# A change to a kernel

A Trainium2 kernel in raw Bass. Each change is traced through the code before it is run; then its result is given, and at the end why.

## The inputs

From the reference program:

~~~python
D_MODEL = 1024
BATCH = 1
SEQ = 256
DEPTH = 1
DEC_BATCH = 8
DEC_SEQ = 1
PAST_LEN = 2048
PAGE_SIZE = 128
POOL_WIDTH = D_MODEL // 2
POOL_GROUPS = 4
POOL_GROUP_DIM = POOL_WIDTH // POOL_GROUPS
POOL_WINDOWS = (2, 4, 8, 16)
POOL_HIST = max(POOL_WINDOWS) - 1
MLSTM_WIDTH = D_MODEL - POOL_WIDTH
MLSTM_HEADS = 4
HEAD_DIM = MLSTM_WIDTH // MLSTM_HEADS
CHUNK = 128
MIX_WIDTH = POOL_WIDTH + MLSTM_WIDTH
IN_COLS = POOL_WIDTH + 4 * MLSTM_WIDTH + 2 * MLSTM_HEADS
N_EXPERTS = 32
TOP_K = 4
D_FF = D_MODEL
SWIGLU_ALPHA = 1.702
SWIGLU_LIMIT = 7.0
MOE_BLOCK = 128
PLE_DIM = 256
DN_ALPHA = (2 * DEPTH) ** 0.25
DN_BETA = (8 * DEPTH) ** -0.25
LN_EPS = 1e-5
F32 = jnp.float32
kernel_name = 'hybrid_pool_mlstm_moe_deepnorm_step'
_drawn_inputs = setup_inputs
def setup_inputs(seed: int = 0) -> dict:
    key = jax.random.key(seed)
    ks = jax.random.split(key, 27)
    def nrm(k, shape, s):
        return s * jax.random.normal(k, shape, F32)
    H, dh = MLSTM_HEADS, HEAD_DIM
    return {
        'x_prompt': nrm(ks[0], (BATCH, SEQ, D_MODEL), 1.0),
        'x_sample': nrm(ks[1], (DEC_BATCH, DEC_SEQ, D_MODEL), 1.0),
        'state_pool': nrm(ks[2], (DEPTH, DEC_BATCH, POOL_HIST, POOL_WIDTH), 1.0),
        'state_mlstm_C': nrm(ks[3], (DEPTH, DEC_BATCH, H, dh, dh), 0.1),
        'state_mlstm_n': nrm(ks[4], (DEPTH, DEC_BATCH, H, dh), 0.1),
        'state_mlstm_m': nrm(ks[5], (DEPTH, DEC_BATCH, H), 0.5),
        'p_prompt': nrm(ks[6], (DEPTH, BATCH, SEQ, PLE_DIM), 1.0),
        'p_sample': nrm(ks[7], (DEPTH, DEC_BATCH, DEC_SEQ, PLE_DIM), 1.0),
        'w_in': nrm(ks[8], (DEPTH, D_MODEL, IN_COLS), D_MODEL ** -0.5),
        'b_i': nrm(ks[9], (DEPTH, H), 0.1),
        'b_f': jax.random.uniform(ks[10], (DEPTH, H), F32, 3.0, 6.0),
        'w_pool': nrm(ks[11], (DEPTH, POOL_GROUPS, POOL_GROUP_DIM, POOL_GROUP_DIM), POOL_GROUP_DIM ** -0.5),
        'pool_scale': 1.0 + nrm(ks[12], (DEPTH, POOL_WIDTH), 0.1),
        'mh_g': 1.0 + nrm(ks[13], (DEPTH, MLSTM_WIDTH), 0.1),
        'w_out': nrm(ks[14], (DEPTH, MIX_WIDTH, D_MODEL), DN_BETA * MIX_WIDTH ** -0.5),
        'ln1_g': 1.0 + nrm(ks[15], (DEPTH, D_MODEL), 0.1),
        'ln1_b': nrm(ks[16], (DEPTH, D_MODEL), 0.02),
        'w_router': nrm(ks[17], (DEPTH, D_MODEL, N_EXPERTS), D_MODEL ** -0.5),
        'b_router': nrm(ks[18], (DEPTH, N_EXPERTS), 0.01),
        'w_mlp1': nrm(ks[19], (DEPTH, N_EXPERTS, D_MODEL, 2 * D_FF), D_MODEL ** -0.5),
        'b_mlp1': nrm(ks[20], (DEPTH, N_EXPERTS, 2 * D_FF), 0.02),
        'w_mlp2': nrm(ks[21], (DEPTH, N_EXPERTS, D_FF, D_MODEL), DN_BETA * D_FF ** -0.5),
        'b_mlp2': nrm(ks[22], (DEPTH, N_EXPERTS, D_MODEL), 0.02),
        'ln2_g': 1.0 + nrm(ks[23], (DEPTH, D_MODEL), 0.1),
        'ln2_b': nrm(ks[24], (DEPTH, D_MODEL), 0.02),
        'w_ple': nrm(ks[25], (DEPTH, PLE_DIM, D_MODEL), DN_BETA * PLE_DIM ** -0.5),
        'w_ple_gate': nrm(ks[26], (DEPTH, D_MODEL, D_MODEL), D_MODEL ** -0.5),
    }
def setup_inputs(seed=0):
    import zlib
    import numpy as np
    out = dict(_drawn_inputs(seed))
    spreads = {}
    factors = {'b_router': 3.347, 'b_mlp1': 8.0, 'b_mlp2': 6.29, 'ln2_b': 2.974}
    for name, (base, spread) in spreads.items():
        noise = np.random.default_rng([zlib.crc32(name.encode()), seed]).standard_normal(out[name].shape)
        drawn = base * np.exp(spread * noise) if base else spread * noise
        out[name] = __import__('jax').numpy.asarray(drawn.astype(out[name].dtype))
    for name, factor in factors.items():
        out[name] = (out[name] * factor).astype(out[name].dtype)
    return out
~~~

## The kernel

This version passes the check below. Parts that the changes do not touch are left out, as marked.

~~~python
from contextlib import ExitStack
import numpy as np
import concourse.bass as bass
from concourse import mybir
F32 = mybir.dt.float32
BF16 = mybir.dt.bfloat16
I32 = mybir.dt.int32
U32 = mybir.dt.uint32
ALU = mybir.AluOpType
ACT = mybir.ActivationFunctionType
AX = mybir.AxisListType
P = 128
D = 1024
KD = D // P
# ... lines 15 to 20 left out
WIDE = HD + 1
HIST = 15
WINDOWS = (2, 4, 8, 16)
STATES = SAMPLES * HEADS
EXPERTS = 32
TOPK = 4
FF = 1024
PLE = 256
BLOCK = 64
PASSES = -(-TOK // BLOCK)
STEP = 4
TABLE = PASSES * EXPERTS + 2 * STEP
GTABLE = TABLE + 1
FAR = 16384.0
ALPHA = 2.0 ** 0.25
EPS = 1e-5
LIMIT = 7.0
SIG = 1.702
SLOTS = 16
SLOT = 2048
UNITS = 12
FIRST = 4
COLUMNS_IN = (0, 512, 1024, 1536, 2048)
T_U, T_Q, T_K, T_V, T_O = range(0, 20, 4)
TILES = 20
ORDER = (0, 2, 1)
C_ID, C_CAUSAL, C_BEFORE, C_ONES, C_SLOT = 0, 128, 256, 384, 512
C_EXP = C_SLOT + BLOCK
C_HIST = C_EXP + EXPERTS
C_CNT = C_HIST + 4 * SAMPLES
C_LIM = C_CNT + 4 * 16
C_BLK = C_LIM + 4
C_EPS = C_BLK + PASSES
C_SEL = C_EPS + 1
C_HEAD = C_SEL + TABLE
C_KIND = C_HEAD + STATES
C_PLACE = C_KIND + 2
C_END = C_PLACE + TABLE
def constants():
    t = np.zeros((P, C_END), np.float32)
    p = np.arange(P)
    t[:, C_ID:C_ID + P] = np.eye(P)
    t[:, C_CAUSAL:C_CAUSAL + P] = p[:, None] <= p[None, :]
    t[:, C_BEFORE:C_BEFORE + P] = p[:, None] < p[None, :]
    t[:, C_ONES:C_ONES + P] = 1.0
    t[:, C_SLOT:C_SLOT + BLOCK] = np.arange(BLOCK)[None, :]
    t[:, C_EXP:C_EXP + EXPERTS] = np.arange(EXPERTS)
    for g, w in enumerate(WINDOWS):
        for b in range(SAMPLES):
            t[b * HIST + HIST + 1 - w:(b + 1) * HIST, C_HIST + g * SAMPLES + b] = 1.0
        t[:, C_CNT + 16 * g:C_CNT + 16 * g + 16] = w / np.minimum(np.arange(16) + 1, w)
    t[:, C_LIM:C_LIM + 4] = BLOCK * np.arange(1, 5)
    t[:, C_BLK:C_BLK + PASSES] = -BLOCK * np.arange(PASSES)
    t[:, C_EPS] = EPS
    t[:, C_SEL:C_SEL + TABLE] = p[:, None] % EXPERTS == np.arange(TABLE)[None, :] % EXPERTS
    t[3 * EXPERTS:, C_SEL:C_SEL + TABLE] = 0.0
    t[:, C_HEAD:C_HEAD + STATES] = p[:, None] % HEADS == np.arange(STATES)[None, :] % HEADS
    t[:, C_KIND:C_KIND + 2] = p[:, None] // HEADS == np.arange(2)[None, :]
    t[:, C_PLACE:C_PLACE + TABLE] = (p % BLOCK)[:, None] + BLOCK * (np.arange(TABLE) // EXPERTS)[None, :]
    return t
def build(nc, consts, x_prompt, x_sample, state_pool, state_C, state_n, state_m, p_prompt, p_sample,
          w_in, b_i, b_f, w_pool, pool_scale, mh_g, w_out, ln1_g, ln1_b, w_router, b_router,
          w_mlp1, b_mlp1, w_mlp2, b_mlp2, ln2_g, ln2_b, w_ple, w_ple_gate,
          y_prompt, y_sample, pool_prompt, C_prompt, n_prompt, m_prompt,
          pool_sample, C_sample, n_sample, m_sample):
    with ExitStack() as ctx:
        def sb(name, shape, dt=F32):
            return ctx.enter_context(nc.sbuf_tensor(name, shape, dt))
        sems = {}
        def sem(name):
            if name not in sems:
                sems[name] = ctx.enter_context(nc.semaphore(name))
            return sems[name]
        ctx.enter_context(nc.allow_non_contiguous_dma(reason="gate columns and small states"))
        ring = sb("ring", [P, SLOTS, SLOT])
        cst = sb("cst", [P, C_END])
        xreg = sb("xreg", [P, 3 * D + 8])
        lnreg = sb("lnreg", [P, 2 * D + 8])
        proj = sb("proj", [P, TILES, TOK])
        xT = sb("xT", [P, KD, TOK])
# ... lines 101 to 106 stand in the diff
        bias_parts = sb("bias_parts", [3 * EXPERTS, 3 * FF], BF16)
        window = sb("window", [P, 2, 16 + SEQ])
        small = sb("small", [P, 160])
        srow = sb("srow", [STATES, 7, HD])
        scol = sb("scol", [P, 4, STATES])
        stat = sb("stat", [P, 64])
        bank = [ctx.enter_context(nc.psum_tensor(f"bank{b}", [P, 512], F32)) for b in range(8)]
        def wide(main, at, lo, hi):
            if hi <= 3:
                return main[:, 0:3 * WIDE].rearrange("p (h d) -> p h d", h=3)[:, lo:hi]
            return bank[3][:, at:at + WIDE].unsqueeze(1)
        V0, M0, V1 = 0, WIDE, 2 * WIDE
        I1, M1 = V0, M0
        HEAD_SETS = ((0, 3), (3, 4))
        logits_bank = {0: bank[4], 2: bank[0], 1: bank[1]}
        TURNED = {0: ((bank[6], 0), (bank[7], 0)), 2: ((bank[1], 256),), 1: ((bank[6], 0), (bank[7], 0))}
        ident = cst[:, C_ID:C_ID + P]
        ones = cst[:, C_ONES:C_ONES + P]
        eps = cst[:, C_EPS:C_EPS + 1]
        xtok = xreg[:, 0:3 * D].rearrange("p (c d) -> p c d", c=3)
        ktok = xreg[:, 0:1024].rearrange("p (c h d) -> p c h d", c=2, h=HEADS)
        vtok = xreg[:, 1024:2056].rearrange("p (c h d) -> p c h d", c=2, h=HEADS)
        decayed = xreg[:, 2056:3080].rearrange("p (c h t) -> p c h t", c=2, h=HEADS)
        hout = lnreg[:, 0:1024].rearrange("p (c h t) -> p c h t", c=2, h=HEADS)
        vweighted = lnreg[:, 1024:1540].rearrange("p (h d) -> p h d", h=HEADS)
        CT = lnreg[:, 1540:2056].rearrange("p (h d) -> p h d", h=HEADS)
        softp = lnreg[0:HEADS, 0:256]
        logf = lnreg[0:HEADS, 256:512]
        cumf = lnreg[0:HEADS, 512:768]
        runmax = lnreg[0:HEADS, 768:1024]
        rows = lnreg[0:HEADS, 1024:1024 + 7 * P].rearrange("h (q t) -> h q t", q=7)
        ROW_G, ROW_EMT, ROW_WK, ROW_SC = 0, 2, 4, 6
        maxdiag = [xreg[32 * c:32 * c + HEADS, 2056 + 512 * c:2568 + 512 * c].rearrange("p (h t) -> p h t", h=HEADS)
                   for c in range(2)]
        gates = sb("gates", [2 * HEADS, TOK])
        gcol = small[:, 0:28]
        dec_b = small[:, 28:32]
        nout = small[0:HEADS, 36:37]
        m1 = small[0:HEADS, 37:38]
        m2 = small[0:HEADS, 38:39]
        nlast = small[0:HEADS, 39:41]
        ddiag = small[0:HEADS, 41:45]
        mhg = small[:, 45:49]
        pscale = small[:, 49:53]
        gbias = small[0:2 * HEADS, 53:54]
        histsum = small[:, 94:126]
        den = small[:, 86:90]
        den2 = small[:, 90:94]
        brout = sb("brout", [1, EXPERTS])
        row_terms = cst[:, C_BEFORE:C_BEFORE + 2 * EXPERTS]
        stack4 = cst[:, C_BEFORE + 2 * EXPERTS:C_BEFORE + 3 * EXPERTS]
        before16 = sb("before16", [P, P], BF16)[:, :]
        ones16 = sb("ones16", [P, P], BF16)[:, :]
        mask = sb("mask", [P, 3, EXPERTS], BF16)[:, :, :]
        wbeta = hist_mix[:, 512:768].rearrange("p (k e) -> p k e", k=KD)
        ncol_out = sb("ncol_out", [HEADS, HD])
        s_gate = stat[0:STATES, 0:2]
        s_col = [stat[0:STATES, 2 + i:3 + i] for i in range(14)]
        (S_M0, S_LF, S_INTER, S_M, S_NM, S_DW, S_SC, S_EMT, S_QK, S_NQ, S_DEN, S_R, S_T, S_RSTD) = range(14)
        s_bn = stat[0:STATES, 16:22]
        s_mv = stat[0:STATES, 22:24]
        h_bn = sb("h_bn", [P, HEADS, 6])
        h_mv = stat[:, 30:38].rearrange("p (h m) -> p h m", h=HEADS)
        h_rstd = stat[:, 38:42]
        ln_bn = stat[:, 42:54]
        row_bn = [ln_bn, h_bn[:, 0:2, :].rearrange("p h s -> p (h s)"), h_bn[:, 2:4, :].rearrange("p h s -> p (h s)")]
        row_mv = [stat[:, 30 + 2 * c:32 + 2 * c] for c in range(3)]
        row_rstd = [stat[:, 38 + c:39 + c] for c in range(3)]
        ln2_cols = small[:, 126:142].rearrange("p (s k) -> p s k", s=2)
        ln1_cols = small[:, 142:158].rearrange("p (s k) -> p s k", s=2)
        ln1_shift = [stat[:, 58 + c:59 + c] for c in range(3)]
        sdiag = scol[0:STATES, 3, :]
        scq = sb("scq", [P, STATES])[:, :]
        ln1_rows_of_pairs = sb("ln1_rows_of_pairs", [P, 2, KD])[:, :, :]
        s_spread = small[0:2 * HEADS, 54:86]
        ukeep = sb("ukeep", [P, 4, HIST + SAMPLES])
        urow = sb("urow", [HIST + SAMPLES, 4 * P])
        SMALL_OUTS = 8
        Cfin = window[:, :, :].rearrange("p a t -> p (a t)")[:, 0:512].rearrange("p (h d) -> p h d", h=HEADS)
        mix2 = hist_mix[0:SAMPLES, :]
# ... lines 187 to 227 left out
        mix_flat = mixT[:, :, :].rearrange("p k n -> p (k n)")
# ... lines 229 to 241 left out
        wrout = sb("wrout", [P, KD, EXPERTS])
        x1T = xT
        total = xT[:, :, :].rearrange("p k n -> p (k n)")[:, 0:2 * D].rearrange("p (c d) -> p c d", c=2)
        x2T = ring[:, 13:15, :].rearrange("p s f -> p (s f)")[:, 0:KD * TOK].rearrange("p (k n) -> p k n", k=KD)
# ... lines 246 to 275 left out
        before = [2 if s < 4 else 1 if s < 10 else 0 for s in range(SLOTS)]
        @block.sync
        def _(sp):
# ... lines 279 to 282 left out
            def load_columns(half):
                sp.dma_start(ring[:, half, :].rearrange("p (k n) -> p k n", k=KD),
# ... lines 285 to 296 left out
            sp.wait_ge(sem("pool_chain"), 1)
            sp.dma_start(wgate[:, :, 0:2 * HEADS], w_in[0, :, 2560:2568].rearrange("(k p) n -> p k n", p=P))\
              .then_inc(sem("gate_in"), 16)
            sp.dma_start(gbias[0:HEADS, :], b_i.rearrange("o h -> h o")).then_inc(sem("gate_in"), 16)
            sp.dma_start(gbias[HEADS:2 * HEADS, :], b_f.rearrange("o h -> h o")).then_inc(sem("gate_in"), 16)
# ... lines 302 to 336 left out
            sp.wait_ge(sem("srow_ready"), 2)
            sp.dma_start(k_row, srow[:, SK, :]).then_inc(sem("qk_row"), 16)
            sp.wait_ge(sem("qk_row"), 32)
            sp.wait_ge(sem("bias_cast"), 3)
            sp.dma_start(kb, k_row.partition_broadcast(P)).then_inc(sem("kb_in"), 16)
            def load_pair(e, j, u):
                s = slot_of(UNITS * j + u)
                sp.dma_start(pair_place(s), pair_weights(e, u)).then_inc(sem(f"slot{s}"), 16)
            def load_next(n):
                load_pair(n // UNITS, n // UNITS, n % UNITS)
            for n in (0, 2):
                sp.wait_ge(sem("tile_ps"), 4 * (slot_of(n) // 2) + 4)
                load_next(n)
            sp.wait_ge(sem("scq_ready"), 1)
            load_next(8)
            sp.wait_ge(sem("mem_ps"), 2)
            for c in range(2):
                sp.dma_start(xtok[:, c, :], x_prompt[0, c * P:(c + 1) * P, :]).then_inc(sem("x_again"), 16)
            sp.dma_start(xtok[0:SAMPLES, 2, :], x_sample[:, 0, :]).then_inc(sem("x_again"), 16)
            sp.wait_ge(sem("tile_ps"), 20)
            load_next(4)
            sp.wait_ge(sem("wsum_ps"), 1)
            sp.dma_start(early_p[:, 0, :], p_prompt[0, 0, P:2 * P, :]).then_inc(sem("p_in"), 16)
            sp.dma_start(early_p[0:SAMPLES, 1, :], p_sample[0, :, 0, :]).then_inc(sem("p_in"), 16)
            sp.wait_ge(sem("Cnew_done"), 1)
            load_next(10)
            sp.wait_ge(sem("hT_ps"), 2)
            sp.dma_start(lnreg[:, 0:D], ln1_g.partition_broadcast(P).rearrange("p o d -> p (o d)"))\
              .then_inc(sem("ln1_in"), 16)
            sp.wait_ge(sem("shT_done"), 1)
            sp.dma_start(early_wple, w_ple[0].rearrange("(k p) n -> p k n", p=P)).then_inc(sem("ple_in"), 16)
            sp.wait_ge(sem("C_out"), 16)
            load_next(6)
            sp.wait_ge(sem("mix_ps"), 5)
            for n in range(12, SLOTS, 2):
                load_next(n)
            for n in range(SLOTS, UNITS * STEP, 2):
                sp.wait_ge(sem("units_used"), n - SLOTS + 2)
                load_next(n)
            def load_body(e, done):
                for n in range(0, UNITS * STEP, 2):
                    sp.wait_ge(sem("units_used"), done + (n - SLOTS + 2))
                    load_pair(e + n // UNITS, n // UNITS, n % UNITS)
            bodies = EXPERTS // STEP
            with sp.Fori(1, bodies) as i:
                load_body(i * STEP, i * (STEP * UNITS))
            sp.wait_ge(sem("passes_ready"), 1)
            npass = sp.value_load(extra[0:1, 0:1], min_val=0, max_val=PASSES - 1) + 1
            with sp.If(npass > 1):
                with sp.Fori(1, npass) as b:
                    with sp.Fori(0, bodies) as i:
                        load_body(i * STEP, b * (EXPERTS * UNITS) + i * (STEP * UNITS))
            sp.nop()
            used = npass * (EXPERTS * UNITS)
            def wait_slot(s):
                sp.wait_ge(sem("units_used"), used + ((s - FIRST) % SLOTS + 1 - SLOTS))
            wait_slot(5)
            sp.dma_start(ring[:, 5, 0:PLE], p_prompt[0, 0, 0:P, :]).then_inc(sem("p_in"), 16)
            sp.dma_start(ring[:, 4, :].rearrange("p (k n) -> p k n", k=2),
                         w_ple[0].rearrange("(k p) n -> p k n", p=P)).then_inc(sem("ple_in"), 16)
            wait_slot(7)
            for i in range(4):
                if 6 + i == 8:
                    wait_slot(9)
                sp.dma_start(ring[:, 6 + i, :].rearrange("p (k n) -> p k n", k=2),
                             w_ple_gate[0, 256 * i:256 * i + 256, :].rearrange("(k p) n -> p k n", p=P))\
                  .then_inc(sem(f"pgate_in{i}"), 16)
            for i, src in enumerate((ln2_g, ln2_b)):
                sp.dma_start(lnreg[:, D * i:D * i + D], src.partition_broadcast(P).rearrange("p o d -> p (o d)"))\
                  .then_inc(sem("ln2_in"), 16)
            for half in range(2):
                sp.wait_ge(sem("y_done"), half + 1)
                sp.dma_start(y_prompt[0, 0:P, PIECES[0][half]], final(0, P)[:, PIECES[0][half]]).then_inc(sem("y_out"), 16)
            sp.wait_ge(sem("y_done"), 3)
            sp.dma_start(y_sample[:, 0, :], final(2, SAMPLES)).then_inc(sem("y_out"), 16)
            for i, s in enumerate(PIECES[1]):
                sp.wait_ge(sem("y_done"), 4 + i)
                sp.dma_start(y_prompt[0, P:2 * P, s], final(1, P)[:, s]).then_inc(sem("y_out"), 16)
            sp.wait_ge(sem("y_out"), 96)
            sp.wait_ge(sem("C_out"), 16)
# ... lines 417 to 422 stand in the diff
                n = CHUNKS[c][1]
                if half == 0:
                    pe.wait_ge(sem(f"x_in{c}"), 16)
                for k in range(4):
                    last = pe.transpose(bank[g][:, k * P:k * P + n],
                                        xtok[0:n, c, (4 * half + k) * P:(4 * half + k + 1) * P], ident[0:n, 0:n])
                last.then_inc(sem("xT_ps"), 1)
            pe.wait_ge(sem("xT_done"), 6)
            def project(t):
                b, j = t // 4, t % 4
                if t >= 2:
                    name, count = tile_done(t - 2)
                    pe.wait_ge(sem(name), count)
                for k in range(KD):
                    if b == 0:
                        if j % 2 == 0 and k == 0:
                            pe.wait_ge(sem(f"slot{j // 2}"), 16)
                        w = ring[:, j // 2, :].rearrange("p (k n) -> p k n", k=KD)[:, k, (j % 2) * P:(j % 2 + 1) * P]
                    else:
                        s = 2 * b + k // 4
                        if j == 0 and k % 4 == 0:
                            pe.wait_ge(sem(f"slot{s}"), 16)
                        w = ring[:, s, :].rearrange("p (k n) -> p k n", k=4)[:, k % 4, j * P:(j + 1) * P]
                    last = pe.matmul(bank[t % 2][:, 0:TOK], w, xT[:, k, :], start=(k == 0), stop=(k == KD - 1))
                last.then_inc(sem("tile_ps"), 1)
            def turn_tokens(dst, first_tile, c):
                for h in range(HEADS):
                    last = pe.transpose(dst[:, h * P:(h + 1) * P], proj[:, first_tile + h, c * P:(c + 1) * P], ident)
                return last
            def pool_mix(g):
                pe.wait_ge(sem("z_ready"), g + 1)
                if g == 0:
                    pe.wait_ge(sem("pool_in"), 48)
                else:
                    pe.wait_ge(sem("pool_done"), g)
                pe.matmul(bank[7][:, 0:TOK], wpool[:, g, :], proj[:, T_U + g, :], start=True, stop=True)\
                  .then_inc(sem("pool_ps"), 1)
            def values(c, dst, at):
                for h in range(HEADS):
                    last = pe.matmul(wide(dst, at, *HEAD_SETS[h // 3])[:, h % 3, :], decayed[:, c, h, :], vtok[:, c, h, :],
                                     start=True, stop=True)
                return last
            def memory(c, dst, at):
                for h in range(HEADS):
                    last = pe.matmul(wide(dst, at, *HEAD_SETS[h // 3])[:, h % 3, :], ktok[:, c, h, :], vweighted[:, h, :],
                                     start=True, stop=True)
                return last
            def turn_heads(c):
                pe.wait_ge(sem("hn_ready"), c + 1)
                if c:
                    pe.wait_ge(sem("hT_done"), c)
                for h in range(HEADS):
                    last = pe.transpose(bank[6][:, h * P:(h + 1) * P], hout[:, c, h, :], ident)
                last.then_inc(sem("hT_ps"), 1)
            project(0)
            project(1)
            pe.wait_ge(sem("gate_in"), 48)
            for k in range(KD):
                q = k % 4
                last = pe.matmul(bank[6][32 * q:32 * q + EXPERTS, 0:TOK], wgate[:, k, :], xT[:, k, :],
                                 start=(k < 4), stop=(k >= 4))
            last.then_inc(sem("gates_ps"), 1)
            project(2)
            pe.wait_ge(sem("gates_done"), 1)
            pe.wait_ge(sem("spread_ready"), 1)
            pe.matmul(bank[6][0:2 * HEADS, 0:TOK], stack4[:, 0:2 * HEADS], gate_parts, start=True, stop=True)\
              .then_inc(sem("gates_ps"), 1)
            project(3)
            pe.wait_ge(sem("gates_done"), 2)
            pe.wait_ge(sem("spread_ready"), 2)
            pe.matmul(bank[5][0:HEADS, 0:SEQ], ident[0:2 * HEADS, HEADS:2 * HEADS], gates[:, 0:SEQ],
                      start=True, stop=True)
            pe.matmul(bank[5][0:STATES, SEQ:SEQ + 2], s_spread, cst[0:2 * HEADS, C_KIND:C_KIND + 2],
                      start=True, stop=True).then_inc(sem("gates_ps"), 1)
            pe.wait_ge(sem("hist_in"), 16)
            for g in range(4):
                last = pe.matmul(bank[7][:, g * SAMPLES:(g + 1) * SAMPLES], hist[0:SAMPLES * HIST, g * P:(g + 1) * P],
                                 cst[0:SAMPLES * HIST, C_HIST + g * SAMPLES:C_HIST + (g + 1) * SAMPLES],
                                 start=True, stop=True)
            last.then_inc(sem("hist_ps"), 1)
# ... lines 503 to 582 left out
            def mix(c, banks, ks, halves=(0, 1)):
                t0, n = CHUNKS[c]
                for half in halves:
                    for k in ks:
                        w = ring[:, k // 2, :].rearrange("p (k n) -> p k n", k=2)
                        last = pe.matmul(banks[half][0:n, :], mixT[:, k, t0:t0 + n],
                                         w[:, k % 2, half * 512:half * 512 + 512], start=(k == 0), stop=(k == KD - 1))
                    if ks[-1] == KD - 1:
                        last.then_inc(sem("mix_ps"), 1)
            def turn_rows(c, half, ready):
# ... lines 593 to 595 left out
                for k in range(4 if c < 2 else KD):
# ... lines 597 to 601 left out
            def router(c, done):
                t0, n = CHUNKS[c]
                pe.wait_ge(sem("x1T_done"), done)
                for k in range(KD):
# ... lines 606 to 628 left out
            mix(0, first, range(4, KD))
# ... lines 630 to 646 left out
            for k in range(KD):
                w = ring[:, k // 2, :].rearrange("p (k n) -> p k n", k=2)
                for q in range(4):
                    last = pe.matmul(bank[3][32 * q:32 * q + SAMPLES, 0:256], mixT[:, k, SEQ:TOK],
                                     w[:, k % 2, 256 * q:256 * q + 256], start=(k == 0), stop=(k == KD - 1))
# ... lines 652 to 655 left out
            mix(1, second, range(4, KD), (0,))
# ... lines 657 to 663 left out
            mix(1, second, range(6, KD), (1,))
# ... lines 665 to 698 left out
            def gather(n):
                for c, (_, m) in enumerate(CHUNKS):
# ... lines 701 to 730 left out
            def expert(n, j):
# ... lines 732 to 739 left out
                for k in range(KD):
# ... lines 741 to 746 left out
                    for q in range(2):
                        for t in range(2):
                            col = FF * t + 512 * q
                            last = pe.matmul(bank[q][BLOCK * t:BLOCK * (t + 1), :], xgT[:, k % 4, k // 4, :],
                                             ring[:, s, col:col + 512], start=False, stop=(k == KD - 1))
                        if k == KD - 1 and q == 0:
# ... lines 753 to 843 left out
            def gate_piece(c, i, before):
                t0, n = CHUNKS[c]
                for k in range(KD):
# ... lines 847 to 850 left out
                    last = pe.matmul(GATE_BANKS[c][i], x2T[:, k, t0:t0 + n], gate_weights(k)[:, PIECES[c][i]],
                                     start=(k == 0), stop=(k == KD - 1))
# ... lines 853 to 864 left out
            for k in range(KD):
                pe.wait_ge(sem("x2T_done"), 16 + k + 1)
                for q in range(4):
                    last = pe.matmul(GATE_BANKS[2][0][32 * q:32 * q + SAMPLES, :], x2T[:, k, SEQ:TOK],
                                     gate_weights(k)[:, 256 * q:256 * q + 256], start=(k == 0), stop=(k == KD - 1))
# ... lines 870 to 875 left out
        def _(dve):
            counts = {}
            def step(ins, name="dve_chain"):
                counts[name] = counts.get(name, 0) + 1
                ins.then_inc(sem(name), 1)
                dve.wait_ge(sem(name), counts[name])
# ... lines 882 to 1048 left out
            def mix_heads(c):
                dve.wait_ge(sem("hT_ps"), c + 1)
                dve.wait_ge(sem("tile_act"), 12)
                for h in range(HEADS):
                    ins = STT(mixT[:, 4 + h, c * P:(c + 1) * P], bank[6][:, h * P:(h + 1) * P], mhg[:, h:h + 1],
# ... lines 1054 to 1093 left out
            for h in range(HEADS):
                ins = STT(mixT[:, 4 + h, SEQ:TOK],
# ... lines 1096 to 1327 left out
        def _(act):
# ... lines 1329 to 1348 left out
            act.wait_ge(sem("gate_in"), 48)
# ... lines 1350 to 1390 left out
            def pool_group(g):
# ... lines 1392 to 1394 left out
                act.activation(mixT[:, g, :], bank[7][:, 0:TOK], ACT.Copy, scale=pscale[:, g:g + 1])\
# ... lines 1396 to 1436 left out
            def turned_rows(c, half, count):
                t0, n = CHUNKS[c]
                b, at = TURNED[c][half]
                ks, width = (4, P) if c < 2 else (KD, n)
# ... lines 1441 to 1490 left out
                    act.activation(sig[:, q, :], glu[:, q, :], ACT.Sigmoid, scale=SIG).then_inc(sem("sig_ready"), 1)
                act.wait_ge(sem("gathered"), n + 2)
                act.copy(hist_mix[:, 0:512], bank[2][:, :]).then_inc(sem("xg_copied"), 1)
                act.wait_ge(sem("aT_ps"), n + 1)
                act.copy(aT, bank[3][:, :].rearrange("p (m s) -> p m s", m=4)).then_inc(sem("aT_done"), 1)
                act.wait_ge(sem("units_used"), n * UNITS + UNITS)
                act.copy(eout, bank[4][:, :]).then_inc(sem("out_done"), 1)
            act.wait_ge(sem("gathered"), 1)
            act.copy(hist_mix[:, 0:512], bank[2][:, :]).then_inc(sem("xg_copied"), 1)
            embedded_early(1)
            act.wait_ge(sem("ple_done"), 3)
            act.nop().then_inc(sem("out_done"), 1)
            act.wait_ge(sem("gates_table"), 2)
            for q in range(1, 4):
                act.copy(gate_table[32 * q:32 * q + SAMPLES, 2, :], gate_table[0:SAMPLES, 2, :])\
                   .then_inc(sem("sample_moved"), 1)
            act.wait_ge(sem("sample_begun"), 1)
            for q in range(4):
                act.copy(sample_sum[32 * q:32 * q + SAMPLES, :].rearrange("b (h j) -> b h j", h=2),
                         sample_row.rearrange("b (h q j) -> b q h j", h=2, q=4)[:, q])\
                   .then_inc(sem("sample_moved"), 1)
            act.wait_ge(sem("passes_ready"), 1)
            npass = act.value_load(extra[0:1, 0:1], min_val=0, max_val=PASSES - 1) + 1
            with act.Fori(0, npass * EXPERTS, STEP) as n:
                for j in range(STEP):
                    expert(n + j, j)
            pT = ring[:, 5, 768:768 + 2 * P].rearrange("p (k n) -> p k n", k=2)
            act.wait_ge(sem("pT_ps"), 2)
            act.copy(pT, P_BANK.rearrange("p (k t) -> p k t", k=2)).then_inc(sem("pT_done"), 1)
            warm = stat[:, 57:58]
            act.activation(warm, eps, ACT.Sqrt)
            def last_root(i, c):
                n = CHUNKS[c][1]
                act.wait_ge(sem("row_mv"), i + 4)
                root(row_rstd[c][0:n, :], row_mv[c][0:n, 1:2], "row_rstd")
            def turned_x2(i, c, ks):
                t0, n = CHUNKS[c]
                for k in ks:
                    if k % 4 == 0:
                        act.wait_ge(sem("x2T_ps"), 2 * i + k // 4 + 1)
                    act.activation(x2T[:, k, t0:t0 + n], (bank[7], bank[4])[k // 4][:, (k % 4) * P:(k % 4) * P + n],
                                   ACT.Identity, bias=ln2_cols[:, 1, k:k + 1], scale=ln2_cols[:, 0, k:k + 1])\
                       .then_inc(sem("x2T_done"), 1)
            def embedded():
                for half in range(2):
                    act.wait_ge(sem("ple_ps"), 4 + half)
                    act.copy(ring[:, 0, 512 * half:512 * half + 512], EMBED_BANKS[0][half][:, :]).then_inc(sem("ple_done"), 1)
            def opened(c, i, count):
                act.wait_ge(sem("gate_ps"), count)
                act.activation(gate_out(c)[:, PIECES[c][i]], GATE_BANKS[c][i], ACT.Sigmoid).then_inc(sem("sig_done"), 1)
            last_root(0, 0)
            act.wait_ge(sem("ln2_cols_in"), 32)
            turned_x2(0, 0, range(4))
            last_root(1, 1)
            turned_x2(0, 0, range(4, KD))
            embedded()
            act.wait_ge(sem("comb_read"), npass * (3 * EXPERTS) + 3)
            for q in range(4):
                act.copy(sample_row.rearrange("b (h q j) -> b q h j", h=2, q=4)[:, q],
                         sample_sum[32 * q:32 * q + SAMPLES, :].rearrange("b (h j) -> b h j", h=2))\
                   .then_inc(sem("sample_moved"), 1)
            last_root(2, 2)
            turned_x2(1, 1, range(KD))
            opened(0, 0, 1)
            opened(0, 1, 2)
            turned_x2(2, 2, range(KD))
            for q in range(4):
                act.copy(ring[0:SAMPLES, 2, 256 * q:256 * q + 256], embedded_samples[32 * q:32 * q + SAMPLES, :])\
                   .then_inc(sem("ple_done"), 1)
            act.wait_ge(sem("gate_ps"), 3)
            for q in range(4):
                act.activation(gate_out(2)[0:SAMPLES, 256 * q:256 * q + 256],
                               GATE_BANKS[2][0][32 * q:32 * q + SAMPLES, :], ACT.Sigmoid).then_inc(sem("sig_done"), 1)
            for i in range(3):
                opened(1, i, 4 + i)
        @block.gpsimd
        def _(pool):
            chain = [0]
            def step(ins):
                chain[0] += 1
# ... lines 1571 to 1576 stand in the diff
                u = proj[:, T_U + g, :]
                name, count = tile_done(T_U + g)
                pool.wait_ge(sem(name), count)
                step(pool.tensor_copy(window[:, 0, 16:], u[:, 0:SEQ]))
                src, shift = 0, 1
                while shift < w:
                    step(pool.tensor_tensor(window[:, 1 - src, 16:], window[:, src, 16:],
                                            window[:, src, 16 - shift:16 + SEQ - shift], ALU.add))
                    src, shift = 1 - src, 2 * shift
                first = window[:, src, 16:32]
                step(pool.tensor_tensor(first, first, cst[:, C_CNT + 16 * g:C_CNT + 16 * g + 16], ALU.mult))
                if g == 0:
                    pool.wait_ge(sem("hist_done"), 1)
                hs = histsum[:, g * SAMPLES:(g + 1) * SAMPLES]
                step(pool.tensor_tensor(hs, hs, u[:, SEQ:TOK], ALU.add))
                step(pool.tensor_scalar(hs, hs, 1.0 / w, None, ALU.mult))
                step(pool.tensor_scalar(window[:, src, 16:], window[:, src, 16:], 1.0 / w, None, ALU.mult))
                step(pool.tensor_copy(ukeep[:, g, 0:HIST], u[:, SEQ - HIST:SEQ]))
                step(pool.tensor_copy(ukeep[:, g, HIST:HIST + SAMPLES], u[:, SEQ:TOK]))
                step(pool.tensor_tensor(u[:, SEQ:TOK], hs, u[:, SEQ:TOK], ALU.subtract))
                step(pool.tensor_tensor(u[:, 0:SEQ], window[:, src, 16:], u[:, 0:SEQ], ALU.subtract))
                pool.engine_nop().then_inc(sem("z_ready"), 1)
            def by_states(out_, in0, in1, op):
                for g in range(0, STATES, 4):
                    chain[0] += 1
                    pool.tensor_tensor(out_[:, g:g + 4, :], in0[:, g:g + 4, :], in1[:, g:g + 4, :], op)\
                        .then_inc(sem("pool_chain"), 1)
                pool.wait_ge(sem("pool_chain"), chain[0])
            pool.wait_ge(sem("cq_in"), 32)
            by_states(qb, qb, Cst, ALU.mult)
            pool.engine_nop().then_inc(sem("scq_parts"), 1)
            pool.wait_ge(sem("wrout_in"), 96)
            pool.wait_ge(sem("hist_done"), 1)
            step(pool.tensor_tensor(wbeta, wrout[:, :, :],
                                    ln1_cols[:, 1, :].unsqueeze(2).to_broadcast([P, KD, EXPERTS]), ALU.mult))
            step(pool.tensor_tensor(wrout[:, :, :], wrout[:, :, :],
                                    ln1_cols[:, 0, :].unsqueeze(2).to_broadcast([P, KD, EXPERTS]), ALU.mult))
            pool.engine_nop().then_inc(sem("wr_ready"), 1)
            pool.wait_ge(sem("sbc_done"), 1)
            by_states(Cst, Cst, scol[:, 0, :].unsqueeze(2).to_broadcast([P, STATES, HD]), ALU.mult)
            pool.wait_ge(sem("sbc_done"), 2)
            pool.wait_ge(sem("kb_in"), 16)
            by_states(kb, kb, scol[:, 1, :].unsqueeze(2).to_broadcast([P, STATES, HD]), ALU.mult)
            by_states(Cst, Cst, kb, ALU.add)
            pool.engine_nop().then_inc(sem("Cnew_done"), 1)
            pool.dma_start(C_sample[0].rearrange("b h v k -> v (b h) k"), Cst).then_inc(sem("C_out"), 16)
            pool.wait_ge(sem("cfin_done"), 3)
            pool.dma_start(pool_sample[0, :, HIST - 1, :], urow[HIST:HIST + SAMPLES, :]).then_inc(sem("small_out"), 16)
            pool.dma_start(C_prompt[0, 0].rearrange("h v k -> v h k"), Cfin).then_inc(sem("small_out"), 16)
            pool.dma_start(n_prompt[0, 0], ncol_out[:, :]).then_inc(sem("small_out"), 16)
            pool.dma_start(m_prompt[0].rearrange("b h -> h b"), m2).then_inc(sem("small_out"), 16)
            pool.wait_ge(sem("sn_ready"), 1)
            pool.dma_start(n_sample[0].rearrange("b h k -> (b h) k"), srow[:, SN, :]).then_inc(sem("small_out"), 16)
            pool.dma_start(m_sample.rearrange("o b h -> (b h) o"), s_col[S_M]).then_inc(sem("small_out"), 16)
            pool.dma_start(pool_sample[0, :, 0:HIST - 1, :], state_pool[0, :, 1:HIST, :]).then_inc(sem("small_out"), 16)
            pool.dma_start(pool_prompt[0, 0], urow[0:HIST, :]).then_inc(sem("small_out"), 16)
            step(pool.memset(gate_table, 0.0))
            step(pool.memset(gate_table[:, :, 0:1], ALPHA))
            pool.engine_nop().then_inc(sem("gates_table"), 1)
            for i, c in enumerate(ORDER):
                n = CHUNKS[c][1]
                table = gate_table[0:n, c, 1:1 + PASSES * EXPERTS].rearrange("p (b e) -> p b e", b=PASSES)
                pool.wait_ge(sem("gate4_ready"), i + 1)
                step(pool.tensor_scalar(table, weight[0:n, c, :].unsqueeze(1).to_broadcast([n, PASSES, EXPERTS]),
                                        gate_sum[0:n, c, 1:2], None, ALU.mult))
            pool.engine_nop().then_inc(sem("gates_table"), 1)
            pool.wait_ge(sem("total_ready"), 2)
            for i, src in enumerate((ln2_g, ln2_b)):
                pool.dma_start(ln2_cols[:, i, :], src[0].rearrange("(k p) -> p k", p=P)).then_inc(sem("ln2_cols_in"), 16)
INPUTS = ["x_prompt", "x_sample", "state_pool", "state_mlstm_C", "state_mlstm_n", "state_mlstm_m", "p_prompt",
          "p_sample", "w_in", "b_i", "b_f", "w_pool", "pool_scale", "mh_g", "w_out", "ln1_g", "ln1_b", "w_router",
          "b_router", "w_mlp1", "b_mlp1", "w_mlp2", "b_mlp2", "ln2_g", "ln2_b", "w_ple", "w_ple_gate"]
OUTPUTS = [(1, SEQ, D), (SAMPLES, 1, D), (1, 1, HIST, 4 * P), (1, 1, HEADS, HD, HD), (1, 1, HEADS, HD), (1, 1, HEADS),
           (1, SAMPLES, HIST, 4 * P), (1, SAMPLES, HEADS, HD, HD), (1, SAMPLES, HEADS, HD), (1, SAMPLES, HEADS)]
def kernel(**inputs):
    import concourse.bacc as bacc
    from concourse.bass_utils import run_bass_kernel_spmd
    nc = bacc.Bacc("TRN2", target_bir_lowering=False, num_devices=1, dynamic_dma_scratch_size=8192)
    arrays = {"in_consts": constants()}
    for name in INPUTS:
# ... lines 1657 to 1663 left out
~~~

## The check

Each version is built for the chip and then run in the instruction-level simulator with its race detector on. The run must end, and the outputs must be finite and agree with the reference within bounds. A version can fail by a data race, a semaphore race, a deadlock, NaN or inf, wrong values, a read of memory that it has not written, or a refusal by the build. The simulator fills memory that was never written with NaN and refuses most reads of bytes that still belong to an earlier tile. The race detector takes semaphore waits and drains, with what follows from them, as order. Queue order serves between TensorE's matmuls and transposes, except in the row-tile case below; on another engine it does not order a compute instruction's write after an earlier compute instruction's read, whatever the distance. It also counts as data races, when nothing orders them, two engines on one PSUM bank and 32-partition quadrant, reads included; two matmuls from different row tiles of one tiling mode into one bank and quadrant; and two Pool instructions in which different Q7 cores both read or both write the same 16 partitions, the cores being counted from each operand's start partition. A wait on an engine's compute instruction covers its earlier compute instructions. Most reads of SBUF or PSUM bytes last written under another tensor's name are refused, padding included.

## Change 1, to the kernel above

~~~diff
--- before.py
+++ after.py
@@ -101,6 +101,7 @@
         mixT = sb("mixT", [P, KD, TOK])
         wgate = mixT[:, :, :].rearrange("p k n -> p (k n)")[:, 0:KD * EXPERTS].rearrange("p (k n) -> p k n", k=KD)
         gate_parts = mixT[:, :, :].rearrange("p k n -> p (k n)")[:, 512:512 + TOK]
+        blank = mixT[:, :, :].rearrange("p k n -> p (k n)")[:, 1024:1024 + 2 * P]
         wpool = sb("wpool", [P, 4, P])
         hist_mix = sb("hist_mix", [P, D])
         hist = hist_mix[:, 0:4 * P]
@@ -417,6 +418,9 @@
             sp.wait_ge(sem("small_out"), 16 * SMALL_OUTS)
         @block.tensor
         def _(pe):
+            pe.wait_ge(sem("pool_chain"), 2)
+            for _ in range(4):
+                pe.matmul(bank[7][:, 0:2 * P], blank[:, 0:P], blank, start=True, stop=True)
             pe.wait_ge(sem("ident_in"), 16)
             for g in range(6):
                 c, half = g // 2, g % 2
@@ -1571,6 +1575,7 @@
                 ins.then_inc(sem("pool_chain"), 1)
                 pool.wait_ge(sem("pool_chain"), chain[0])
             step(pool.memset(wgate, 0.0))
+            step(pool.memset(blank, 0.0))
             step(pool.memset(window[:, :, 0:16], 0.0))
             pool.wait_ge(sem("cst_in"), 16)
             for g, w in enumerate(WINDOWS):
~~~

### Trace

1. The hunks in order.
 - Hunk 1 adds `blank`, a view of `mixT` at flat columns 1024 to 1279, all 128 partitions, fp32. No new allocation.
 - Hunk 2 puts a wait `pool_chain` >= 2 and four matmuls at the head of the TensorE queue. They write `bank[7][:, 0:256]` and read `blank` as both operands.
 - Hunk 3 adds `step(pool.memset(blank, 0.0))` between the memsets of `wgate` and `window`. Every later `pool_chain` value grows by one.

2. View geometry. `CHUNKS` is left out, but `ukeep` and the gate code give TOK = SEQ + SAMPLES = 256 + 8 = 264. `mixT` then has 8 * 264 = 2112 columns per partition, so 1280 is inside. `wgate` takes 0 to 255 and `gate_parts` 512 to 775. `blank` starts at 1024 and touches neither. The `wgate` DMA and the gate matmuls therefore keep their bytes. In 3-D terms `blank` covers k=3 columns 232 to 263 and k=4 columns 0 to 223.

3. Are the operands written before the matmuls read them? Pool's `step` increments by 1 and waits each time: `wgate` gives 1, `blank` gives 2, `window` gives 3. A value of 2 can only come from completion of the `blank` memset. All 256 columns over 128 partitions are written under the name `mixT`, the same name the matmuls read. The read is initialised and ordered.

4. Do shifted counts break a wait? Inside Pool, `chain[0]` is counted by `step` and `by_states`, so these waits follow the shift. The printed outside wait is SP's `sp.wait_ge(sem("pool_chain"), 1)` before the `wgate` DMA; the first increment is still the `wgate` memset. Nothing printed outside Pool wants the window memset at 2. Pool itself uses `window` after its own wait at 3. Waits in the omitted lines are not visible.

5. Can the new wait be met by different increments, or hang? Only Pool raises `pool_chain` in the printed code, and the third memset is issued after Pool has waited for 2, so values 1 and 2 are fixed to their instructions. Pool waits on nothing before these memsets, and nothing in them needs TensorE. The wait ends. The following `ident_in` wait is unchanged.

6. Matmul legality. Stationary is `blank[:, 0:P]`, 128 by 128; moving is 128 by 256; output is 256 fp32 columns, 1 KiB, within one 2 KiB bank. Output partitions are 128, matching 128 stationary columns. Both operands are fp32, start at partition 0 and are in SBUF. Both operands overlapping is harmless, as both are reads.

7. Bank 7 among engines. The four writes are all TensorE with a full-height array, so queue order serves. The next printed writers are the history matmuls (contraction 120, still all four row groups) and `pool_mix`, all with `start=True`. The Trainium skill's PSUM page says such a first matmul clears the written bits of the bank's quadrants and overwrites, so the zeros leave no trace. The opening transposes use banks 0 to 5. Readers of bank 7 such as `pool_group` come behind `pool_ps`; a history reader would follow `hist_ps`. Matmuls complete in program order, and a wait on a TensorE instruction covers its earlier ones. No printed read meets the new writes in flight.

8. Who overwrites `blank` later? ACT writes `mixT[:, g, :]` in `pool_group(g)`; g=3 hits 1024 to 1055. Its input is the `pool_mix(3)` result in bank 7, behind the warm-up matmuls; the exact wait is among left-out lines, but that data already needed it. DVE writes `mixT[:, 4, 0:128]` in `mix_heads(0)`, after `dve.wait_ge(sem("hT_ps"), c + 1)`, which covers the warm-up reads and, through TensorE's wait at 2, the memset. `mix_heads(1)` waits for 2 of the same semaphore. The contents that `mix` reads are written over the zeros: k=3 by ACT, k=4 by DVE.

9. Could an early scratch view of `mix_flat` lie on 1024 to 1279? Its definitions after the `mix_flat` line are left out. The printed early users, `wgate` and `gate_parts`, are clear of it. This stays the residual risk.

10. Pool neighbours. The three memsets are separated by waits and touch disjoint bytes, each from partition 0, so no cross-core overlap remains unordered. The delay to `window` is only time.

11. Weighing: no fault is found. The riskiest new access is the TensorE read of `blank` against the later DVE write to `mixT[:, 4, ...]`, closed by the `hT_ps` wait; the read against the memset is closed by `pe.wait_ge(sem("pool_chain"), 2)`. The forecast is that the version passes, with unseen aliases and waits as the doubt.

Verdict before the run: it passes the check (chance of passing: 91 in 100).

### Result

The version passed the check. It also gave the right result on a Trainium2 chip.

## Why change 1 passed

A near version failed with a data race:

~~~text
RaceCondition: Single-core race (core 0)
WRITE(mixT) without proper synchronization with prior op READ(mixT) which is PE instruction #4, but this WRITE is only synchronized with PE instructions through #0. The current op is SDMA packets on HWDGE queue of SP (qSPDynamicHW) engines 0,1,2,3,4,5,6,7,8,9,10,11,12,13,14,15 (#6 on engine 0).
Prior Instruction I-646 :  PE Matmult out=[dt.float32@bank7_set:[[512, 32], [1, 256]]] in=[dt.float32@mixT_set:[[2112, 128], [1, 256]], dt.float32@mixT_set:[[2112, 128], [1, 32]]] start_tensor_calc=True stop_tensor_calc=True tile_size=(128, 32) tile_position=(0, 0) 
[cut]
~~~

From that version to this one:

~~~diff
--- before.py
+++ after.py
@@ -102,4 +102,5 @@
         wgate = mixT[:, :, :].rearrange("p k n -> p (k n)")[:, 0:KD * EXPERTS].rearrange("p (k n) -> p k n", k=KD)
         gate_parts = mixT[:, :, :].rearrange("p k n -> p (k n)")[:, 512:512 + TOK]
+        blank = mixT[:, :, :].rearrange("p k n -> p (k n)")[:, 1024:1024 + 2 * P]
         wpool = sb("wpool", [P, 4, P])
         hist_mix = sb("hist_mix", [P, D])
@@ -418,8 +419,7 @@
         @block.tensor
         def _(pe):
-            pe.wait_ge(sem("pool_chain"), 1)
+            pe.wait_ge(sem("pool_chain"), 2)
             for _ in range(4):
-                pe.matmul(bank[7][0:EXPERTS, 0:KD * EXPERTS], wgate[:, 0, :], wgate.rearrange("p k n -> p (k n)"),
-                          start=True, stop=True)
+                pe.matmul(bank[7][:, 0:2 * P], blank[:, 0:P], blank, start=True, stop=True)
             pe.wait_ge(sem("ident_in"), 16)
             for g in range(6):
@@ -1576,4 +1576,5 @@
                 pool.wait_ge(sem("pool_chain"), chain[0])
             step(pool.memset(wgate, 0.0))
+            step(pool.memset(blank, 0.0))
             step(pool.memset(window[:, :, 0:16], 0.0))
             pool.wait_ge(sem("cst_in"), 16)
~~~

The easiest break is between the four opening matmuls and the SP queue. SP runs `sp.wait_ge(sem("pool_chain"), 1)` and then DMAs the gate weights into `wgate[:, :, 0:2 * HEADS]`, with no wait on TensorE. In the near version the matmuls also waited only for 1 and read `wgate`, so the DMA could overwrite bytes still being read. The message names this pair: a write to `mixT` from SP's DMA queue against the read by PE instruction #4, a matmul into bank7 with 32 output partitions and 256 columns.

The differing lines remove the shared bytes. `blank` is `mixT` columns 1024 to 1279, while `wgate` is 0 to 255 and `gate_parts` 512 to 775. `step(pool.memset(blank, 0.0))` makes count 2, and `pe.wait_ge(sem("pool_chain"), 2)` orders the read after it. SP's wait still means the `wgate` memset.

The deciding rule, from the check and the message, is that a write after another queue's read needs a semaphore path from that read. The later printed DVE writes have one: `dve.wait_ge(sem("hT_ps"), c + 1)`. Whether the near version would go wrong on the chip was not run.

The trace in hindsight. Step 2 decided it: the recount gives 8 * 264 = 2112 columns and `blank` disjoint from the `wgate` DMA's bytes. Step 3 adds the memset order. Step 11 ranked the later DVE write as riskiest; the near version shows the sharper edge was SP's DMA, whose wait at 1 has no tie to TensorE.

Step 4 is false in "The printed outside wait is SP's": TensorE's new wait at 2 also stands outside Pool. Both counts are right.

Step 8's ACT order and step 9's scratch views rested on left-out lines. The pass settles both for the checker, and the chip run gave the right result.

To carry over. When a warm-up matmul borrows a buffer as dummy input, list every DMA or engine that later writes those bytes and check that each waits on the matmul, not merely on the memset both share.
